# A change to a kernel

A Trainium2 kernel in raw Bass. Each change is traced through the code before it is run; then its result is given, and at the end why.

## The inputs

From the reference program:

~~~python
D_MODEL = 1024
BATCH = 1
SEQ = 1024
DEPTH = 1
DEC_BATCH = 8
DEC_SEQ = 1
PAST_LEN = 8192
PAGE_SIZE = 128
EPS = 1e-6
Q_BLOCK = 128
MLA_HEADS = 8
MLA_NOPE = 64
MLA_ROPE = 32
MLA_V = 64
Q_LORA = 256
KV_LORA = 128
ROPE_BASE = 10000.0
MLA_SCALE = (MLA_NOPE + MLA_ROPE) ** -0.5
DSA_HEADS = 8
DSA_HEAD_DIM = 64
DSA_SCALE = DSA_HEAD_DIM ** -0.5
IDX_HEADS = 8
IDX_DIM = 64
IDX_TOPK_MAX = 256
REL_BUCKETS = 32
REL_MAX_DIST = 128
N_EXPERTS = 64
TOP_K = 6
N_GROUPS = 8
TOPK_GROUPS = 4
D_EXPERT = 256
D_SHARED = 256
ROUTED_SCALE = 2.5
EXPERT_BLOCK = 128
MLA_OUT = MLA_HEADS * MLA_V
DSA_OUT = DSA_HEADS * DSA_HEAD_DIM
MIX_WIDTH = MLA_OUT + DSA_OUT
IN_SIZES = (Q_LORA, KV_LORA, MLA_ROPE, DSA_OUT, DSA_OUT, DSA_OUT, IDX_HEADS * IDX_DIM, IDX_DIM, IDX_HEADS)
D_IN = Q_LORA + KV_LORA + MLA_ROPE + 3 * DSA_OUT + IDX_HEADS * IDX_DIM + IDX_DIM + IDX_HEADS
kernel_name = 'hymba_mla_dsa_moe_adaln_step'
~~~

The reference program's inputs, by name, type and shape:

~~~text
x_prompt: float32 [1, 1024, 1024]
x_sample: float32 [8, 1, 1024]
cache_mla_latent: float32 [1, 640, 128, 128]
cache_mla_krope: float32 [1, 640, 128, 32]
cache_dsa_k: float32 [1, 640, 128, 8, 64]
cache_dsa_v: float32 [1, 640, 128, 8, 64]
cache_idx_k: float32 [1, 640, 128, 64]
page_table: int32 [8, 64]
c_prompt: float32 [1, 1024]
c_sample: float32 [8, 1024]
rel_bias: float32 [32, 8]
w_ada: float32 [1, 1024, 6144]
b_ada: float32 [1, 6144]
g_attn_norm: float32 [1, 1024]
w_in: float32 [1, 1024, 2536]
g_q_lora: float32 [1, 256]
w_q_up: float32 [1, 256, 768]
g_kv_lora: float32 [1, 128]
w_kv_up: float32 [1, 128, 1024]
g_mla_qn: float32 [1, 64]
g_mla_qr: float32 [1, 32]
g_mla_kn: float32 [1, 64]
g_mla_kr: float32 [1, 32]
g_dsa_q: float32 [1, 64]
g_dsa_k: float32 [1, 64]
w_out: float32 [1, 1024, 1024]
g_ffn_norm: float32 [1, 1024]
w_router: float32 [1, 1024, 64]
b_router: float32 [1, 64]
w_e_gu: float32 [1, 64, 1024, 512]
w_e_down: float32 [1, 64, 256, 1024]
w_s_gu: float32 [1, 1024, 512]
w_s_down: float32 [1, 256, 1024]
~~~

## The kernel

This version passes the check below. Parts that the changes do not touch are left out, as marked.

~~~python
import math
from contextlib import ExitStack
import numpy as np
import concourse.bass as bass
from concourse import mybir
F32 = mybir.dt.float32
I32 = mybir.dt.int32
U32 = mybir.dt.uint32
BF16 = mybir.dt.bfloat16
ALU = mybir.AluOpType
ACT = mybir.ActivationFunctionType
AX = mybir.AxisListType
RMAX = bass.bass_isa.ReduceOp.max
P = 128
D = 1024
# ... lines 16 to 18 left out
NTOK = SEQ + NS
# ... lines 20 to 28 left out
NE, TK, NG, TKG, DE = 64, 6, 8, 4, 256
# ... lines 30 to 34 left out
NC9 = NS + 1
GRP = 64
TILE = 32
N64, N32 = 2, 4
NL = N64 + N32
NQ = -(-(NE + (NTOK * TK - NE) // GRP + -(-NTOK // GRP)) // 4) + 1
NQ += 1 - NQ % 2
LANE_ROWS = [(v // 2, GRP * (v % 2), GRP) for v in range(N64)] + [(1, GRP * (N64 - 2) + TILE * w, TILE) for w in range(N32)]
LANES = [[v for v in range(NL) if LANE_ROWS[v][0] == u] for u in range(2)]
# ... lines 44 to 46 left out
NBLK = 2 * NQ
# ... lines 48 to 123 left out
def build(nc, T):
    root = ExitStack()
    with root:
        sem_cache = {}
        def sem(name):
            if name not in sem_cache:
                sem_cache[name] = nc.alloc_semaphore(name)
            return sem_cache[name]
# ... lines 132 to 138 left out
        sb, _ = alloc(root)
        K = sb("K", [P, CONST.shape[1]])
        G = {"K": K, "c": lambda k: K[:, CONST_AT[k][0]:CONST_AT[k][0] + CONST_AT[k][1]]}
        for n in ("Aa", "Ba", "cT"):
            G[n] = sb(n, [P, KD, NC9])
        G["gate"] = sb("gate", [P, NT + 1, TK])
        G["slot"] = sb("slot", [P, NT + 1, 8], I32)
        G["expert"] = sb("expert", [NL + 1, P], I32)
        G["loads"] = sb("loads", [1, NL * NQ], I32)
        G["nblk"] = sb("nblk", [1, 2], I32)
# ... lines 149 to 153 left out
        for st in (stage_ada, stage_in, stage_prompt, stage_out, stage_dispatch, stage_routed,
                   stage_combine):
            stage_name[0] = st.__name__[6:] + "_"
            if st is stage_ada:
                weights_in = root.enter_context(ExitStack())
                G["Win"] = alloc(weights_in)[0]("Win", [P, KD, D_IN])
                G["x0"], G["s_x0"] = alloc(weights_in)[0]("x0", [P, D]), nc.alloc_semaphore("x_first")
                G["xn"] = [alloc(weights_in)[0](f"xn{i}", [P, D]) for i in range(2)]
                G["h0"] = alloc(weights_in)[0]("h0", [P, KD, P])
                G["st"], G["epst"] = alloc(weights_in)[0]("st", [P, 4, NT + 1]), alloc(weights_in)[0]("epst", [P, 1])
                G["s_tail"] = nc.alloc_semaphore("in_last_stores")
                G["s_win"] = [nc.alloc_semaphore(f"win{g}") for g in range(len(in_cols()))]
            if st is stage_prompt:
                scores_kept = root.enter_context(ExitStack())
                G["SD"] = scores_kept.enter_context(nc.sbuf_tensor("SD", [P, NS // 2, PAGE + 1], F32, side="right"))
            if st is stage_dispatch:
                weights_ex = root.enter_context(ExitStack())
                G["ex_WG"] = [alloc(weights_ex)[0](f"exWG{i}", [P, KD, 2 * DE]) for i in range(4)]
                G["s_wg"] = [nc.alloc_semaphore(f"wg_first{i}") for i in range(4)]
# ... lines 173 to 178 stand in the diff
            if st is stage_out:
                G["z"] = root.enter_context(nc.sbuf_tensor("out_z", [P, NT + 1 - ZOUT, D], F32, side="right"))
                logits_kept = root.enter_context(ExitStack())
                for n, shape in (("lg", [P, NT + 1, NE]), ("hWG", [P, KD, 2 * DE]), ("hWD", [P, 2, D]), ("hT", [P, KD, P]), ("br", [P, NE])):
                    G[n] = logits_kept.enter_context(nc.sbuf_tensor("kept_" + n, shape, F32, side="right"))
                G["s_hwg"], G["s_hwd"], G["s_br"] = (nc.alloc_semaphore("kept_" + n) for n in ("wg", "wd", "br"))
                G["z_out"] = logits_kept.enter_context(nc.sbuf_tensor("z_out", [P, ZOUT, D], F32, side="right"))
            with ExitStack() as ctx:
                st(nc, T, G, sem, *alloc(ctx))
            if st is stage_in:
                weights_in.close()
                nc.clear_and_free_semaphores(G["s_win"] + [G["s_x0"]])
            if st is stage_prompt:
                nc.clear_and_free_semaphores([G["s_tail"]])
            if st is stage_prompt:
                scores_kept.close()
            if st is stage_dispatch:
                logits_kept.close()
                nc.clear_and_free_semaphores([G["s_hwg"], G["s_hwd"], G["s_br"]])
            if st is stage_out:
                G["keep"].close()
                nc.clear_and_free_semaphores(G["s_wo"] + G["s_mix"])
# ... lines 201 to 206 stand in the diff
def serial(eng, s):
    n = [0]
    def link(ins):
        n[0] += 1
        ins.then_inc(s, 1)
        eng.wait_ge(s, n[0])
    return link
def stage_ada(nc, T, G, sem, sb, ps):
    K, c = G["K"], G["c"]
    cs = sb("cs", [NC9, D])
    sc = sb("sc", [NC9, D])
    cT = G["cT"]
    W = [sb(f"Wada{i}", [P, 2048]) for i in range(KD)]
    mod = sb("mod", [P, 512])
# ... lines 221 to 223 left out
    one = sb("one", [P, KD * NC9])
    pt, pg, pm, pb = ps("pt"), ps("pg"), ps("pm"), ps("pb")
    s_k, s_c, s_w, s_b = sem("ada_const"), sem("ada_c"), [sem(f"ada_w{i}") for i in range(KD)], sem("ada_b")
    s_sc, s_cT, s_cTs, s_mm, s_mod, s_z = (sem("ada_" + n) for n in ("silu", "cT", "cTs", "mm", "mod", "z"))
    s_tr, s_gt, s_v = sem("ada_tr"), sem("ada_gt"), sem("ada_v")
    px = [ps("px0"), ps("px1")]
    x, xn, h0, st, epst = G["x0"], G["xn"], G["h0"], G["st"], G["epst"]
    s_ss, s_rt, s_rd, s_xn, s_xt = (sem("ada_x" + n) for n in ("ss", "rt", "rd", "n", "t"))
    with nc.Block() as block:
        @block.sync
        def _(sp):
            sp.dma_start(K[:, :], T["const"]).then_inc(s_k, 16)
            sp.dma_start(cs[0:NS, :], T["c_sample"]).then_inc(s_c, 16)
            sp.dma_start(cs[NS:NC9, :], T["c_prompt"]).then_inc(s_c, 16)
            sp.dma_start(gr[:, :], T["g_attn_norm"][0].rearrange("(k p) -> k p", p=P)).then_inc(s_c, 16)
            sp.dma_start(x[:, :], T["x_prompt"][0, 0:P, :]).then_inc(G["s_x0"], 16)
            for k in range(KD):
                if k == 4:
                    sp.wait_ge(s_xn, 1)
                    sp.dma_start(x[:, :], T["x_prompt"][0, P:2 * P, :]).then_inc(G["s_x0"], 16)
                sp.dma_start(W[k][:, :], T["w_ada"][0, k * P:(k + 1) * P, 0:2048]).then_inc(s_w[k], 16)
                if k == 0:
                    sp.wait_ge(s_z, 1)
                    for j in range(4):
                        sp.dma_start(badd[32 * j:32 * j + NC9, :], T["b_ada"][:, 512 * j:512 * j + 512].to_broadcast([NC9, 512])).then_inc(s_b, 16)
            sp.wait_ge(s_xn, 2)
            sp.dma_start(x[:, :], T["x_prompt"][0, 2 * P:3 * P, :]).then_inc(G["s_x0"], 16)
        @block.scalar
        def _(act):
            act.wait_ge(s_c, 48)
            act.activation(sc[:, :], cs[:, :], ACT.Sigmoid).then_inc(s_sc, 1)
            act.wait_ge(s_z, 1)
            for t in range(2):
                act.wait_ge(G["s_x0"], 16 * (t + 1))
                act.activation(xn[t][:, :], x[:, :], ACT.Square, accum_out=st[:, 0, t:t + 1]).then_inc(s_ss, 1)
                act.wait_ge(s_ss, t + 1)
                act.activation(st[:, 1, t:t + 1], st[:, 0, t:t + 1], ACT.Sqrt, scale=1.0 / D, bias=epst[:, 0:1]).then_inc(s_rt, 1)
                act.wait_ge(s_rd, t + 1)
                act.activation(xn[t][:, :], x[:, :], ACT.Copy, scale=st[:, 2, t:t + 1]).then_inc(s_xn, 1)
            act.wait_ge(s_w[KD - 2], 16)
            for (a, b), s in list(zip(in_cols(), G["s_win"]))[0:2]:
                act.dma_start(G["Win"][:, :, a:b], T["w_in"][0, :, a:b].rearrange("(k p) n -> p k n", p=P)).then_inc(s, 16)
        @block.tensor
        def _(pe):
            pe.wait_ge(s_k, 16)
            pe.wait_ge(s_sc, 2)
            for k in range(KD):
                m = pe.transpose(pt[:, k * NC9:(k + 1) * NC9], sc[:, k * P:(k + 1) * P], c("ident")[0:NC9, 0:NC9])
            m.then_inc(s_cT, 1)
            pe.transpose(pg[:, 0:KD], gr[:, :], c("ident")[0:KD, 0:KD]).then_inc(s_gt, 1)
            pe.wait_ge(s_cTs, 1)
            pe.wait_ge(s_z, 1)
            for k in range(KD):
                pe.wait_ge(s_w[k], 16)
                for j in range(4):
                    m = pe.matmul(pm[32 * j:32 * j + NC9, :], cT[:, k, :], W[k][:, 512 * j:512 * j + 512], start=(k == 0), stop=(k == KD - 1))
                if k == 3:
                    pe.wait_ge(s_xn, 1)
                    for z in range(KD):
                        tx = pe.transpose(px[z // 4][:, (z % 4) * P:(z % 4 + 1) * P], xn[0][:, z * P:(z + 1) * P], c("ident"))
                    tx.then_inc(s_xt, 1)
            m.then_inc(s_mm, 1)
            pe.wait_ge(s_mod, 1)
            for z in range(4):
                m = pe.transpose(pb[:, z * P:(z + 1) * P], mod[:, z * P:(z + 1) * P], c("ident"))
            m.then_inc(s_tr, 1)
        @block.vector
        def _(dve):
# ... lines 292 to 295 left out
            dve.sem_inc(s_z, 1)
# ... lines 297 to 300 left out
            dve.tensor_copy(cT[:, :, :].rearrange("p k n -> p (k n)"), pt[:, 0:KD * NC9]).then_inc(s_cTs, 1)
            dve.wait_ge(s_gt, 1)
            link(dve.tensor_copy(gT[:, :], pg[:, 0:KD]))
            for t in range(2):
                dve.wait_ge(s_rt, t + 1)
                dve.reciprocal(st[:, 2, t:t + 1], st[:, 1, t:t + 1]).then_inc(s_rd, 1)
            dve.wait_ge(s_b, 16 * 4)
            dve.wait_ge(s_mm, 1)
            dve.tensor_tensor(mod[:, :], pm[:, :], badd[:, :], ALU.add).then_inc(s_mod, 1)
            half = lambda j: pb[:, :].rearrange("p (z j r) -> p j z r", z=4, j=4)[:, j:j + 2, :, 0:NC9]
# ... lines 311 to 314 left out
            link(dve.tensor_tensor(G["Aa"][:, :, :], G["Aa"][:, :, :], gT[:, :].unsqueeze(2).to_broadcast([P, KD, NC9]), ALU.mult))
            dve.wait_ge(s_xt, 1)
            for k in range(KD):
                m = dve.tensor_scalar(h0[:, k, :], px[k // 4][:, (k % 4) * P:(k % 4 + 1) * P], G["Aa"][:, k, NS:NC9], G["Ba"][:, k, NS:NC9],
# ... lines 319 to 327 left out
def stage_in(nc, T, G, sem, sb, ps):
    c = G["c"]
    NTT = NT + 1
# ... lines 331 to 337 left out
    pr = [sb(f"pr{i}", [P, D_IN]) for i in range(3)]
    st, epst = G["st"], G["epst"]
# ... lines 340 to 358 left out
    s_ss, s_rs, s_xn, s_t, s_h, s_p, s_e, s_eps, s_b, s_w2, s_v = (
        sem("in_" + n) for n in ("ss", "rstd", "xn", "t", "h", "p", "evac", "eps", "b", "weights", "v"))
    s_x, s_wc, s_cs = sem("in_x"), G["s_win"], [sem("in_cs0"), sem("in_cs1")]
    s_o, s_qT, s_ckT, s_q, s_root, s_rooted, s_rows, s_tT, s_te, s_rd, s_vc = (
# ... lines 363 to 368 stand in the diff
        @block.sync
        def _(sp):
            def load(t):
                if t < 3 or t >= NTT:
# ... lines 373 to 386 left out
            for step in range(NTT + 2):
# ... lines 388 to 390 left out
                if t < NTT:
                    if t >= 2:
                        sp.wait_ge(s_rows, t - 1)
# ... lines 394 to 398 left out
                sp.wait_ge(s_rows, t + 1)
# ... lines 400 to 408 left out
                done = s_o if t < NTT - 1 else G["s_tail"]
# ... lines 410 to 413 left out
                sp.dma_start(T["wi"][rs, :], p_[0:R, C_WI:C_WI + H]).then_inc(done, 16)
                sp.dma_start(T["vm"][rs, :], vm[k][0:R, :]).then_inc(done, 16)
                sp.dma_start(T["vd"][rs, :], p_[0:R, C_VD:C_VD + 512]).then_inc(done, 16)
                if order[t] == NT:
# ... lines 418 to 423 stand in the diff
                sp.dma_start(T["kmT"][:, :, ts].rearrange("h d s -> d h s"), tq[0:QK, 8:16, 0:R]).then_inc(done, 16)
                sp.dma_start(T["tdT"][:, :, ts].rearrange("h d s -> d h s"), td[:, :, 0:R]).then_inc(done, 16)
                if t < NTT - 1:
                    sp.wait_ge(s_o, 16 * (11 * (t + 1) + 3 * (NT in order[0:t + 1])))
                    sp.sem_inc(s_rd, 1)
                if t == NTT - 3:
                    for j in range(4):
# ... lines 431 to 441 stand in the diff
                if t >= NTT:
                    return
                R = R_[t]
# ... lines 445 to 450 left out
                act.activation(xn[t % 2][0:R, :], x[0:R, :], ACT.Square, accum_out=st[0:R, 0, t:t + 1]).then_inc(s_ss, 1)
                act.wait_ge(s_ss, t + 1)
                act.activation(st[0:R, 1, t:t + 1], st[0:R, 0, t:t + 1], ACT.Sqrt, scale=1.0 / D, bias=epst[0:R, 0:1]).then_inc(s_rs, 1)
                act.wait_ge(s_rs, 2 * t + 2)
                act.activation(xn[t % 2][0:R, :], x[0:R, :], ACT.Copy, scale=st[0:R, 2, t:t + 1]).then_inc(s_xn, 1)
# ... lines 456 to 476 left out
            def late_weights(k):
                act.dma_start(Win[:, :, late(k % 4)], T["w_ada"][0, k * P:(k + 1) * P, 2048:6 * D].rearrange("p (c n) -> p c n", c=8)
# ... lines 479 to 482 left out
            for step in range(NTT + 2):
# ... lines 484 to 521 left out
                    late_weights(2)
                if 0 <= t < NTT:
                    roots(t, (6,))
                take(step, 3)
# ... lines 526 to 531 stand in the diff
                if t >= NTT:
                    return
                R = R_[t]
                pe.wait_ge(s_xn, t + 1)
# ... lines 536 to 572 left out
            def turn_operands(t):
# ... lines 574 to 576 left out
                pe.wait_ge(s_rows, t + 1)
# ... lines 578 to 599 left out
            def low_rank(t):
# ... lines 601 to 605 left out
                if t >= 1:
                    pe.wait_ge(s_rows, t)
# ... lines 608 to 613 left out
            def late_modulation(k):
# ... lines 615 to 617 left out
                for b in range(2):
                    for j in range(4):
                        m = pe.matmul(pp[b][32 * j:32 * j + NC9, :], G["cT"][:, k, :], Win[:, 4 * b + j, late(k % 4)], start=(k == 0), stop=(k == KD - 1))
# ... lines 621 to 640 left out
        def _(dve):
# ... lines 642 to 671 left out
            def root_x(t):
                if t < NTT:
                    dve.wait_ge(s_rs, 2 * t + 1)
                    dve.reciprocal(st[0:R_[t], 2, t:t + 1], st[0:R_[t], 1, t:t + 1]).then_inc(s_rs, 1)
            def scale_h(t):
# ... lines 677 to 681 left out
                for k in range(KD):
                    src = pt[k // 4][:, (k % 4) * P:(k % 4) * P + R_[t]]
                    if order[t] < NT:
                        dve.tensor_scalar(hT[t % 2][:, k, :], src, G["Aa"][:, k, NS:NC9], G["Ba"][:, k, NS:NC9],
# ... lines 686 to 691 left out
            def mix(t):
# ... lines 693 to 726 left out
                dve.sem_inc(s_rows, 1)
# ... lines 728 to 734 left out
            for b in range(2):
                kept = pr[(NTT - 3) % 3]
                dve.tensor_tensor(kept[:, late(2 + b)], pp[b][:, :], kept[:, late(b)], ALU.add).then_inc(s_lmod, 1)
# ... lines 738 to 745 left out
    ctxw, sbw, _ = scoped(nc)
# ... lines 747 to 759 left out
def all_scores(nc, T, G, sem, sb, ps, U, W, FIRST, widths, at):
# ... lines 761 to 763 left out
    NP2, NQ, NKI = NS // 2, 4, 8
    NG = NP2 * NQ
# ... lines 766 to 780 left out
    idx, idxf = sb("didx", [P, NP2, NQ], I32), sb("didxf", [P, NP2, NQ])
# ... lines 782 to 789 left out
    s_pg, s_dq, s_idx, s_qt, s_qb, s_T, s_evd, s_eva, s_S, s_R, s_z, s_wx, s_wc, s_ws, s_sd = (
        sem("di_" + n) for n in ("pg", "q", "idx", "qt", "qb", "T", "evd", "eva", "S", "R", "z", "wx", "wc", "ws", "sd"))
    s_kg = [sem(f"di_k{i}") for i in range(NKI)]
    idx_rows = T["cache_idx_k"][0].rearrange("n (j s) d -> (n j) (s d)", j=NQ)
# ... lines 794 to 799 left out
    LEAD = 4
    pairs = [[LEAD + 2 * g, LEAD + 2 * g + 1] if g < 4 else [LEAD + 4 + g] for g in range(NG)]
    def halves(g):
        us = [i for n in pairs[g] for i in range(at_unit[n], at_unit[n + 1])]
# ... lines 804 to 809 left out
    with nc.Block() as block:
        @block.sync
        def _(sp):
# ... lines 813 to 829 left out
            sp.wait_ge(G["s_tail"], 16 * 19)
# ... lines 831 to 840 left out
        def _(pool):
            pool.wait_ge(s_idx, 1)
            for g in range(NG):
                if g == NFREE:
                    pool.wait_ge(G["s_tail"], 16 * 19)
                if g >= NKI:
                    pool.wait_ge(s_T, 4 * (g - NKI + 1))
                if g >= 4:
                    pool.wait_ge(s_kg[(g - 4) % NKI], 16 * ((g - 4) // NKI + 1))
                pool.indirect_dma_start(out=KI[g % NKI][:, :, :].rearrange("p s d -> p (s d)"), out_offset=None, in_=idx_rows,
                                        in_offset=bass.IndirectOffsetOnAxis(ap=idx[:, g // NQ, g % NQ:g % NQ + 1], axis=0)).then_inc(s_kg[g % NKI], 16)
        @block.tensor
        def _(pe):
# ... lines 854 to 883 left out
            def products(g):
# ... lines 885 to 891 left out
                pr = g // NQ
# ... lines 893 to 896 left out
            def weigh(g):
                pr, q = divmod(g, NQ)
# ... lines 899 to 902 left out
                z = pZ[:, h0:h0 + 256].rearrange("p (q g u w) -> p q g u w", q=2, g=NQ, u=4)
                for a in range(4):
                    m = pe.matmul(z[:, :, q, :, 2 * a:2 * a + 2], RL[g % 2][:, a * P:(a + 1) * P], WS[:, pr, :], start=True, stop=True)
                m.then_inc(s_z, 1)
# ... lines 907 to 921 left out
            pe.wait_ge(G["s_tail"], 16 * 19)
            turns(0, range(4))
            for g in range(NG):
                early, late = halves(g)
# ... lines 926 to 930 left out
                for i in late:
# ... lines 932 to 936 left out
        def _(act):
# ... lines 938 to 960 left out
            for g in range(NG):
                early, late = halves(g)
# ... lines 963 to 969 left out
                if g >= 2:
                    act.wait_ge(s_z, g - 1)
                act.activation(RL[g % 2][:, :], pS[:, :], ACT.Relu, scale=IDX ** -0.5).then_inc(s_R, 1)
                for i in late:
                    relu(i)
        @block.vector
        def _(dve):
# ... lines 977 to 979 left out
            link(dve.tensor_scalar(idxf[:, :, :], pagef[:, :].unsqueeze(2).to_broadcast([P, NP2, NQ]), float(NQ), None, ALU.mult))
            link(dve.tensor_tensor(idx[:, :, :], idxf[:, :, :], c("iota")[:, 0:NQ].unsqueeze(1).to_broadcast([P, NP2, NQ]), ALU.add))
# ... lines 982 to 1003 left out
            dve.wait_ge(G["s_tail"], 16 * 19)
# ... lines 1005 to 1033 left out
            def take(pr):
                dve.wait_ge(s_z, NQ * (pr + 1))
# ... lines 1036 to 1052 left out
            for g in range(NG):
                hs = [2 * n + a for n in pairs[g - 1] for a in range(2)] if g else []
                if g % NQ == 1 and g > NQ:
                    take(g // NQ - 1)
# ... lines 1057 to 1062 left out
            for n in pairs[NG - 1]:
# ... lines 1064 to 1077 left out
def attend(nc, T, G, sem, sb, ps, U, X, thr, FIRST, widths, at):
# ... lines 1079 to 1129 left out
    def evacuated(eng, upto):
        if dve_upto[upto]:
            eng.wait_ge(s_evd, dve_upto[upto])
        if upto - dve_upto[upto]:
            eng.wait_ge(s_eva, upto - dve_upto[upto])
    with nc.Block() as block:
# ... lines 1136 to 1177 left out
        def _(pool):
            once = serial(pool, s_zp)
            def values(k):
                pr, a, b = chunks[k]
                w = b - a
                pool.wait_ge(s_zd, k + 1)
                once(pool.tensor_tensor(zB[:, 0:w, 1, :], zB[:, 0:w, 0, :], zrow[:, pr, a:b].unsqueeze(2).to_broadcast([P, w, 16]), ALU.mult))
                pool.tensor_tensor(zB[:, 0:w, 0, :], zB[:, 0:w, 0, :], zpos[:, a:b].unsqueeze(2).to_broadcast([P, w, 16]), ALU.mult).then_inc(s_zb, 1)
            pool.memset(open_row[:, 0:SEQ - P], 0.0).then_inc(s_row, 1)
            pool.tensor_copy(open_row[:, SEQ - P:SEQ], c("causal")).then_inc(s_row, 1)
            pool.wait_ge(s_row, 2)
            pool.wait_ge(s_bi, 16)
            for i in range(NT):
                if i >= 1:
                    pool.wait_ge(s_nm, 16 * i)
                if i >= FIRST:
                    pool.wait_ge(s_fin, i - FIRST + 1)
                w = min(2 * P, widths[i])
                m = U[:, at[i] + widths[i] - w:at[i] + widths[i]] if i >= FIRST else open_row[:, SEQ - w:SEQ]
                pool.tensor_tensor(mb[:, :, 2 * P - w:2 * P], bias[:, :, 2 * P - w:2 * P],
                                   m.unsqueeze(1).to_broadcast([P, H, w]), ALU.add).then_inc(s_mb, 1)
                for n in range(8 * i, 8 * i + 8):
                    if 0 <= n - CHUNK0 < len(chunks):
                        values(n - CHUNK0)
# ... lines 1202 to 1285 left out
        def evac(eng, n, dve):
            for x in range(gfirst[n], gfirst[n + 1]):
                if on_dve[x] == dve:
                    a, b0, cnt, _ = groups[x]
                    eng.wait_ge(s_T, x + 1)
                    if n >= 2:
                        eng.wait_ge(s_O, n - 1)
                    dst = PT[n % 2][a][:, b0:b0 + cnt, :].rearrange("p a q -> p (a q)")
                    if dve:
                        eng.tensor_copy(dst, pT[x % 2][:, 0:cnt * P]).then_inc(s_evd, 1)
                    else:
                        eng.activation(dst, pT[x % 2][:, 0:cnt * P], ACT.Copy).then_inc(s_eva, 1)
# ... lines 1298 to 1484 left out
def sample_mla(nc, T, G, sem, sb, ps, pagef, X, W, thr, FIRST, widths, at):
# ... lines 1486 to 1528 left out
    (s_in, s_idx, s_v, s_pp, s_qt, s_T, s_ev, s_KN, s_sq, s_red, s_add, s_z, s_zi,
# ... lines 1530 to 1553 left out
    for pr in range(NP2):
# ... lines 1555 to 1583 left out
        pr, r = divmod(u, per)
        return [(pr - 1, k) for k in steps if k == r] if pr else []
    with nc.Block() as block:
        @block.sync
        def _(sp):
# ... lines 1589 to 1594 left out
            sp.wait_ge(s_z, 1)
# ... lines 1596 to 1620 left out
        def _(pool):
# ... lines 1622 to 1627 left out
            pool.sem_inc(s_z, 1)
# ... lines 1629 to 1759 left out
        def _(act):
# ... lines 1761 to 1797 left out
            for u, (pr, ch, k, cnt) in enumerate(uses):
                evac(u + 1)
                if k >= 0:
                    for a in range(cnt):
# ... lines 1802 to 1811 left out
                        if i is not None and tau in COUNT_AT:
# ... lines 1813 to 1818 left out
        def _(dve):
# ... lines 1820 to 1896 left out
            def search(fc, tau):
# ... lines 1898 to 1909 left out
                if tau == 15 and upper(fc) is not None:
# ... lines 1911 to 2017 left out
def stage_out(nc, T, G, sem, sb, ps):
# ... lines 2019 to 2021 left out
    mod = {n: (sb("r_" + n, [P, D]), sb("rs_" + n, [NS, D])) for n in ("ga", "sf", "cf")}
# ... lines 2023 to 2027 left out
    junk, st, epst = sb("ojunk", [P, D]), sb("ost", [P, 3, NT + 1]), sb("oeps", [P, 1])
# ... lines 2029 to 2051 left out
    s_m, s_mt, s_mte, s_y, s_x1, s_ss, s_rt, s_h, s_ht, s_hte, s_r, s_lg, s_v, s_z, s_mi = (sem("ou_" + n) for n in names)
    s_in, s_xi, s_st = G["s_mix"], [sem("ou_xi0"), sem("ou_xi1")], [sem("ou_s0"), sem("ou_s1")]
# ... lines 2054 to 2056 left out
    with nc.Block() as block:
        @block.sync
        def _(sp):
            def gate_rows():
                sp.dma_start(mod["ga"][0][:, :], T["mod"][NS:NC9, 2 * D:3 * D].to_broadcast([P, D])).then_inc(s_ga, 16)
                sp.dma_start(mod["ga"][1][:, :], T["mod"][0:NS, 2 * D:3 * D]).then_inc(s_ga, 16)
            def constants():
                for j, n in ((3, "sf"), (4, "cf")):
                    sp.dma_start(mod[n][0][:, :], T["mod"][NS:NC9, j * D:(j + 1) * D].to_broadcast([P, D])).then_inc(s_m, 16)
                    sp.dma_start(mod[n][1][:, :], T["mod"][0:NS, j * D:(j + 1) * D]).then_inc(s_m, 16)
# ... lines 2067 to 2105 left out
        def _(pool):
            def key(j):
                if j >= 4:
                    pool.wait_ge(s_sj, j - 3)
                pool.indirect_dma_start(out=KS[j % 4][:, :], out_offset=None, in_=k_rows,
                                        in_offset=bass.IndirectOffsetOnAxis(ap=grow[:, j:j + 1], axis=0)).then_inc(s_k[j], 16)
            def value(j):
                pool.indirect_dma_start(out=VS[j % 8][:, :], out_offset=None, in_=v_rows,
                                        in_offset=bass.IndirectOffsetOnAxis(ap=grow[:, j:j + 1], axis=0)).then_inc(s_vg[j // 8], 16)
            pool.wait_ge(s_w[1], 16)
            for j in range(4):
                key(j)
            pool.wait_ge(s_m, 96)
            for j in range(8):
                value(j)
            for j in range(4, 16):
                key(j)
            pool.wait_ge(s_sc, 1)
            pool.partition_all_reduce(bias[:, :, :].rearrange("p j h -> p (j h)"), S[:, :, :].rearrange("p j h -> p (j h)"), P, RMAX).then_inc(s_top, 1)
            pool.wait_ge(s_pv, 1)
            for j in range(8, 16):
                value(j)
# ... lines 2128 to 2211 left out
        def _(act):
# ... lines 2213 to 2216 left out
            def ht(t, R):
                act.wait_ge(s_h, t + 1)
                R2 = P if t == NT else R
                act.dma_start(T["h2"][t * P:t * P + R2, :], h2[t % 2][0:R2, :]).then_inc(s_st[t % 2], 16)
# ... lines 2221 to 2229 left out
            act.wait_ge(s_z, 1)
            for t, R in tiles():
# ... lines 2232 to 2244 left out
                act.activation(junk[0:R, :], z_tile(G, t)[0:R, :], ACT.Square, accum_out=st[0:R, 0, t:t + 1]).then_inc(s_ss, 1)
                act.wait_ge(s_ss, t + 1)
                act.activation(st[0:R, 1, t:t + 1], st[0:R, 0, t:t + 1], ACT.Sqrt, scale=1.0 / D, bias=epst[0:R, 0:1]).then_inc(s_rt, 1)
# ... lines 2248 to 2251 left out
            act.wait_ge(s_st[0], 16 * 5)
            act.wait_ge(s_st[1], 16 * 4)
        @block.vector
        def _(dve):
            link = serial(dve, s_v)
            link(dve.memset(epst[:, :], EPS))
            dve.sem_inc(s_z, 1)
# ... lines 2259 to 2319 left out
            def norm_rows():
                dve.wait_ge(s_m, 96)
                A = mod["cf"]
# ... lines 2323 to 2327 left out
            for t, R in tiles():
                a = 0 if t < NT else 1
                if t >= 2:
                    dve.wait_ge(s_st[t % 2], 16 * (t // 2))
# ... lines 2332 to 2335 left out
                for n in range(2):
# ... lines 2337 to 2348 left out
                    link(dve.tensor_tensor(z_tile(G, t)[0:R, sl], pY[n][0:R, :], mod["ga"][a][0:R, sl], ALU.mult))
# ... lines 2350 to 2356 left out
                link(dve.reciprocal(st[0:R, 2, t:t + 1], st[0:R, 1, t:t + 1]))
                link(dve.scalar_tensor_tensor(out=h2[t % 2][0:R, :], in0=z_tile(G, t)[0:R, :], scalar=st[0:R, 2, t:t + 1], in1=mod["cf"][a][0:R, :],
                                              op0=ALU.mult, op1=ALU.mult))
                dve.tensor_tensor(h2[t % 2][0:R, :], h2[t % 2][0:R, :], mod["sf"][a][0:R, :], ALU.add).then_inc(s_h, 1)
# ... lines 2361 to 2378 left out
def stage_dispatch(nc, T, G, sem, sb, ps):
    c, lg = G["c"], G["lg"]
    NTT = NT + 1
# ... lines 2382 to 2386 left out
    SC, BI, S1, tot, car, pre = (borrow(2, NTT * NE * x, NTT * NE, NTT) for x in range(6))
# ... lines 2388 to 2392 left out
    eb, nq = sb("geb", [P, NL + 1]), sb("gnq", [P, 1])
    reach, first = sb("greach", [P, NL]), sb("gfirst", [P, NL])
# ... lines 2395 to 2397 left out
    cut, back, place, lane = sb("gcut", [P, NL]), sb("gback", [P, 2]), sb("gplace", [P, NTT, 8]), sb("glane", [P, NTT, 8])
# ... lines 2399 to 2415 left out
    s_sv, s_ls, s_ix, s_k = (sem("gd_" + n) for n in ("sv", "list", "ix", "k"))
# ... lines 2417 to 2424 left out
    with nc.Block() as block:
        @block.sync
        def _(sp):
# ... lines 2428 to 2432 left out
            sp.dma_start(gf[:, :], T["mod"][NS:NC9, 5 * D:6 * D].to_broadcast([P, D])).then_inc(s_hm, 16)
            sp.dma_start(gfs[:, :], T["mod"][0:NS, 5 * D:6 * D]).then_inc(s_hm, 16)
# ... lines 2435 to 2444 left out
            for v in range(NL):
                sp.dma_start(G["loads"][0:1, v * NQ:(v + 1) * NQ], G["expert"][v:v + 1, 0:NQ]).then_inc(s_m, 16)
            sp.dma_start(G["nblk"][0:1, 0:1], G["expert"][NL:NL + 1, 0:1]).then_inc(s_m, 16)
            sp.wait_ge(s_m, 16 * (NL + 1))
            expert = [sp.value_load(G["loads"][0:1, v * NQ:v * NQ + 1], min_val=0, max_val=NE - 1) for v in range(4)]
            for v in (2, 0, 1, 3):
# ... lines 2451 to 2458 stand in the diff
        def _(act):
            act.activation(SC[:, :, :], lg[:, :, :], ACT.Sigmoid).then_inc(s_sg, 1)
            def take_gu(m):
                R = rows(m)
# ... lines 2463 to 2487 left out
        def _(pool):
            for m in range(NTT):
                R = rows(m)
                pool.wait_ge(s_hsg, 2 * m + 2)
                pool.tensor_tensor(sg[m % 2][0:R, :], sg[m % 2][0:R, :], gu[m % 2][0:R, 0:DE], ALU.mult).then_inc(s_ha1, 1)
                pool.wait_ge(s_ha1, m + 1)
                if m >= 2:
                    pool.wait_ge(s_hat, m - 1)
                pool.tensor_tensor(av[m % 2][0:R, :], sg[m % 2][0:R, :], gu[m % 2][0:R, DE:2 * DE], ALU.mult).then_inc(s_ha, 1)
            pool.wait_ge(s_ls, 1)
            for u in range(2):
                pool.tensor_copy(G["ex_ix"][u][:, :], G["list"][:, u:u + 1]).then_inc(s_ix, 1)
                pool.wait_ge(s_ix, u + 1)
                pool.sem_inc(s_k, 1)
                pool.indirect_dma_start(out=G["ex_X"][u][:, :], out_offset=None, in_=T["h2"],
                                        in_offset=bass.IndirectOffsetOnAxis(ap=G["ex_ix"][u][:, 0:1], axis=0)).then_inc(G["s_rows"][u], 16)
        @block.tensor
        def _(pe):
# ... lines 2506 to 2545 left out
            def heads():
                pe.wait_ge(s_eb, 1)
                pe.transpose(pE[0:NL + 1, :], eb[:, :], c("ident")).then_inc(s_et, 1)
# ... lines 2549 to 2568 left out
        def _(dve):
# ... lines 2570 to 2629 left out
            link(dve.tensor_copy(f(pre)[:, 0:512], pC[:, :]))
            link(dve.tensor_copy(f(pre)[:, 512:W], pD))
# ... lines 2632 to 2678 left out
            for v in range(NL):
                link(dve.tensor_scalar(reach[:, v:v + 1], nq[:, :], float(v if v < N64 else v - N64), c("part"), ALU.mult, ALU.add))
            inside, here = S2[:, 0:NL, :], SV[:, 0:NL, :]
            each = lambda v: v.unsqueeze(1).to_broadcast([P, NL, NE])
            at = reach[:, :].unsqueeze(2).to_broadcast([P, NL, NE])
            for x, (a, b) in enumerate(((0, N64), (N64, NL))):
# ... lines 2685 to 2692 left out
            link(dve.tensor_reduce(eb[:, 0:NL], here, AX.X, ALU.add))
            link(dve.tensor_scalar(first[:, :], first[:, :], 1.0, c("row0"), ALU.min, ALU.subtract))
            link(dve.tensor_scalar(first[:, :], first[:, :], 0.0, None, ALU.max))
            link(dve.scalar_tensor_tensor(out=eb[:, 0:NL], in0=first[:, :], scalar=float(NE), in1=eb[:, 0:NL], op0=ALU.mult, op1=ALU.add))
            link(dve.tensor_copy(eb[:, NL:NL + 1], nq[:, :]))
# ... lines 2698 to 2703 left out
            link(dve.tensor_tensor(SV[:, :, :], pre[:, :, :], car[:, :, :], ALU.add))
# ... lines 2705 to 2740 left out
            for t in range(NTT):
# ... lines 2742 to 2748 left out
                if t == 5:
                    dve.wait_ge(s_et, 1)
                    dve.tensor_copy(G["expert"][:, :], pE[0:NL + 1, :]).then_inc(s_ex, 1)
# ... lines 2752 to 2759 left out
def stage_routed(nc, T, G, sem, sb, ps):
    c, pre = G["c"], "ex_"
    GU0, Y0, XT0 = 4, 7, 7
    WG = G["ex_WG"] + [sb(f"{pre}WG{i}", [P, KD, 2 * DE]) for i in range(4, NL)]
    WD = [sb(f"{pre}WD{i}", [P, 2, D]) for i in range(NL)]
    X = G["ex_X"]
    XT = [sb(f"{pre}XT{i}", [P, KD, P]) for i in range(2)]
    sg = [sb(f"{pre}sg{i}", [P, DE]) for i in range(2)]
    av = [sb(f"{pre}av{i}", [P, DE]) for i in range(2)]
    AT = [sb(f"{pre}AT{i}", [P, 2, P]) for i in range(2)]
    Y = [sb(f"{pre}Y{i}", [P, D]) for i in range(2)]
    ix = G["ex_ix"]
    pX, pG, pA, pY = [ps(pre + "pX0"), ps(pre + "pX1")], [ps(pre + "pG0"), ps(pre + "pG1")], ps(pre + "pA"), [ps(pre + "pY0"), ps(pre + "pY1")]
    names = ("ix", "xt", "xe", "gu", "sg", "a1", "a", "at", "ate", "y", "ye", "k")
# ... lines 2774 to 2781 stand in the diff
    every = lambda t, step, k: t[:, :].rearrange("p (r k) -> p k r", k=step)[:, k, :]
    out = T["yblk"]
    def run(eng, pair):
        used = eng.value_load(G["nblk"][0:1, 0:1], min_val=0, max_val=NQ)
        with eng.Fori(0, NQ // 2) as i:
            for q in range(1, 3):
                with eng.If(i * 2 + q < used):
                    pair(i, q)
    with nc.Block() as block:
        @block.sync
        def _(sp):
            def weights(i, j):
                load = [sp.value_load(G["loads"][0:1, bass.ds(i * 2 + (v * NQ + j), 1)], min_val=0, max_val=2 * NE - 1) for v in range(NL)]
                for u in range(2):
                    for m, (used, landed) in enumerate(((s_gh, s_w), (s_gu, s_wb))):
                        sp.wait_ge(used, i * 4 + (2 * j + u + 3))
                        for v in LANES[u]:
                            rows = T["w_e_gu"][0, bass.ds(load[v] % NE, 1)].rearrange("a (p k) n -> p (a k) n", p=P)
                            sp.dma_start(WG[v][:, half(m), :], rows[:, half(m), :],
                                         cond=load[v] >= NE, bounds_check="skip_entire_dma").then_inc(landed[v], 16)
                for v in range(NL):
                    sp.wait_ge(s_y, i * 8 + (4 * j + 2 * LANE_ROWS[v][0] + 5))
                    sp.dma_start(WD[v][:, :, :], T["w_e_down"][0, bass.ds(load[v] % NE, 1)].rearrange("a (p k) n -> p (a k) n", p=P),
                                 cond=load[v] >= NE, bounds_check="skip_entire_dma").then_inc(s_wd[v], 16)
            expert = [sp.value_load(G["loads"][0:1, v * NQ:v * NQ + 1], min_val=0, max_val=NE - 1) for v in range(NL)]
            for v in range(4, NL):
                sp.dma_start(WG[v][:, :, :], T["w_e_gu"][0, bass.ds(expert[v], 1)].rearrange("a (p k) n -> p (a k) n", p=P)).then_inc(s_wg0[v], 16)
            for v in range(NL):
                sp.dma_start(WD[v][:, :, :], T["w_e_down"][0, bass.ds(expert[v], 1)].rearrange("a (p k) n -> p (a k) n", p=P)).then_inc(s_wd0[v], 16)
            run(sp, weights)
        @block.gpsimd
        def _(pool):
            def fetch(b):
                pool.indirect_dma_start(out=X[b][:, :], out_offset=None, in_=T["h2"],
                                        in_offset=bass.IndirectOffsetOnAxis(ap=ix[b][:, 0:1], axis=0)).then_inc(s_x[b], 16)
            def gather_next(i, q):
                for u in range(2):
                    ahead = 2 * q + 2 + u
                    pool.wait_ge(s_xt, i * 8 + (2 * (ahead - 2) + 2 + XT0))
                    pool.tensor_copy(ix[u][:, :], G["list"][:, bass.ds(i * 4 + ahead, 1)]).then_inc(s_ix, 1)
                    pool.wait_ge(s_ix, i * 4 + (ahead + 1))
                    pool.sem_inc(s_k, 1)
                    fetch(u)
            pool.sem_inc(s_ix, 2)
            gather_next(0, 0)
            run(pool, gather_next)
        @block.tensor
        def _(pe):
# ... lines 2830 to 2838 left out
            def pair(i, q):
# ... lines 2840 to 2868 left out
                def down(u, n):
                    if n == 0:
                        pe.wait_ge(s_ate, n0 + u + 1 + 1)
                        for v in LANES[u]:
                            if first:
                                pe.wait_ge(s_wd0[v], 16)
# ... lines 2875 to 2894 left out
        def _(act):
            act.sem_inc(s_ye, 2)
            act.sem_inc(s_ate, 1)
            for u in range(2):
                act.dma_start(T["pad"][u:u + 1, :], c("iota")[0:1, :]).then_inc(s_st[u], 16)
            def pair(i, q):
# ... lines 2901 to 2909 left out
                def take_y(u, n):
                    act.wait_ge(s_y, (n0 + u) * 2 + n + 1 + Y0)
                    if n == 0:
                        act.wait_ge(s_st[u], (i * 2 + q) * 16 + 16)
# ... lines 2914 to 2920 left out
                for u in range(2):
                    act.wait_ge(s_ye, (n0 + u) * 2 + 2 + 2)
                    act.dma_start(out.rearrange("(t p) d -> t p d", p=P)[bass.ds(n0 + u, 1)].rearrange("a p d -> p (a d)"),
                                  Y[u][:, :]).then_inc(s_st[u], 16)
# ... lines 2925 to 2927 left out
        def _(dve):
# ... lines 2929 to 2937 left out
            def pair(i, q):
# ... lines 2939 to 2945 left out
                for u in range(2):
                    for n in range(2):
                        dve.wait_ge(s_xt, i * 8 + (4 * q + 4 + 2 * u + n + 1 + XT0))
                        dve.wait_ge(s_gu, n0 + u + 1 + GU0)
# ... lines 2950 to 2962 stand in the diff
    order = list(enumerate(tiles()[ZOUT:] + tiles()[0:ZOUT]))
    NV = 2
    G["z_out"] = sb("cz", [P, ZOUT, D])
    s_zl = sem("cb_zl")
# ... lines 2967 to 2979 left out
    s_m, s_v, s_w, s_p, s_t, s_a, s_z, s_o = (sem("cb_" + n) for n in ("m", "v", "w", "p", "t", "a", "z", "o"))
    s_ev, s_ep = [sem(f"cb_ev{i}") for i in range(NE_)], [sem(f"cb_ep{i}") for i in range(NE_)]
    y_p, y_s = T["o0"][0], T["o1"].rearrange("b s d -> (b s) d")
    with nc.Block() as block:
        @block.sync
        def _(sp):
            for i, x in enumerate((SV, GT)):
                sp.dma_start(flat(x), T["p"][i * P:(i + 1) * P, 0:(NT + 1) * NE]).then_inc(s_g, 16)
# ... lines 2988 to 2993 stand in the diff
            for i, (t, R) in order[:-1]:
                sp.wait_ge(s_z, i + 1)
                sp.dma_start(token_rows(y_p, y_s, t), z_tile(G, t)[0:R, :]).then_inc(s_o, 16)
            i, (t, R) = order[-1]
            for n in range(2):
                sp.wait_ge(s_z, i + n + 1)
                sp.dma_start(token_rows(y_p, y_s, t)[:, halves[n]], z_tile(G, t)[0:R, halves[n]]).then_inc(s_o, 16)
# ... lines 3001 to 3006 stand in the diff
                    pool.wait_ge(s_a, i - NE_ + 1)
                for k in list(range(NV, TK)) + list(range(NV)):
                    pool.indirect_dma_start(out=E[i % NE_][0:R, k, :], out_offset=None, in_=T["yblk"],
                                            in_offset=bass.IndirectOffsetOnAxis(ap=G["slot"][0:R, t, k:k + 1], axis=0)
                                            ).then_inc((s_ev if k < NV else s_ep)[i % NE_], 16)
        @block.scalar
        def _(act):
            for i, (t, R) in order:
                if i >= 2:
                    act.wait_ge(s_p, i - 1)
                act.wait_ge(s_gt, 1 + min(j for j, (a, b) in enumerate(parts) if a <= t < b))
                for k in range(NV, TK):
                    a = act.activation(W[i % 2][0:R, k - NV, 0:R], c("ident")[0:R, 0:R], ACT.Copy, scale=G["gate"][0:R, t, k:k + 1])
                a.then_inc(s_w, 1)
        @block.tensor
        def _(pe):
            for i, (t, R) in order:
                pe.wait_ge(s_w, i + 1)
                pe.wait_ge(s_ep[i % NE_], 16 * (TK - NV) * (i // NE_ + 1))
                if i >= 2:
                    pe.wait_ge(s_t, i - 1)
                for n in range(2):
                    for k in range(NV, TK):
                        m = pe.matmul(pS[i % 2][n][0:R, :], W[i % 2][0:R, k - NV, 0:R], E[i % NE_][0:R, k, n * 512:(n + 1) * 512],
                                      start=(k == NV), stop=(k == TK - 1))
                    if n == 0 and i == NT:
                        m.then_inc(s_half, 1)
                m.then_inc(s_p, 1)
        @block.vector
        def _(dve):
# ... lines 3037 to 3046 left out
            for i, (t, R) in order:
# ... lines 3048 to 3053 left out
                if i == NT:
                    dve.wait_ge(s_zl, 16 * ZOUT)
                    for n, h in enumerate(halves):
# ... lines 3057 to 3059 left out
                        dve.tensor_tensor(z_tile(G, t)[0:R, h], z_tile(G, t)[0:R, h], a[:, h], ALU.add).then_inc(s_z, 1)
# ... lines 3061 to 3071 left out
                dve.tensor_tensor(z_tile(G, t)[0:R, :], z_tile(G, t)[0:R, :], a, ALU.add).then_inc(s_z, 1)
# ... lines 3073 to 3078 left out
_SCRATCH = {"mod": (NC9, 6 * D), "p": (NTOK, D_IN), "wi": (NTOK, H), "vm": (NTOK, 512), "vd": (NTOK, 512), "qm": (NTOK, H * QK),
# ... lines 3080 to 3086 left out
    arrays, T = {}, {}
# ... lines 3088 to 3090 left out
        T[name] = nc.dram_tensor(f"in_{name}", a.shape, mybir.dt.from_np(a.dtype), kind="ExternalInput").ap()
# ... lines 3092 to 3096 left out
        T[name] = nc.dram_tensor(f"s_{name}", shape, F32).ap()
# ... lines 3098 to 3102 left out
~~~

## The check

Each version is built for the chip and then run in the instruction-level simulator with its race detector on. The run must end, and the outputs must be finite and agree with the reference within bounds. A version can fail by a data race, a semaphore race, a deadlock, NaN or inf, wrong values, a read of memory that it has not written, or a refusal by the build. The simulator fills memory that was never written with NaN and refuses most reads of bytes that still belong to an earlier tile.

## Change 1, to the kernel above

~~~diff
--- before.py
+++ after.py
@@ -173,6 +173,7 @@
                 G["ex_X"] = [alloc(weights_ex)[0](f"exX{i}", [P, D]) for i in range(2)]
                 G["ex_ix"] = [alloc(weights_ex)[0](f"exix{i}", [P, 1], I32) for i in range(2)]
                 G["s_rows"] = [nc.alloc_semaphore(f"ex_rows{i}") for i in range(2)]
+                G["s_st"], G["s_stored"] = [nc.alloc_semaphore(f"ex_st{i}") for i in range(2)], nc.alloc_semaphore("ex_stored")
             if st is stage_prompt:
                 G["keep"] = root.enter_context(ExitStack())
                 G["s_wo"], G["s_mix"] = ([nc.alloc_semaphore(f"{n}{i}") for i in range(2)] for n in ("out_first_w", "out_first_m"))
@@ -201,6 +202,8 @@
             if st is stage_routed:
                 weights_ex.close()
                 nc.clear_and_free_semaphores(G["s_wg"] + G["s_rows"])
+            if st is stage_combine:
+                nc.clear_and_free_semaphores(G["s_st"] + [G["s_stored"]])
             nc.clear_and_free_semaphores(list(sem_cache.values()))
             nc.all_engine_barrier()
             sem_cache.clear()
@@ -363,6 +366,10 @@
         sem("mx_" + n) for n in ("o", "qT", "ckT", "q", "root", "rooted", "rows", "tT", "te", "stored", "vm"))
     s_lw, s_lm, s_lb, s_lmod = [sem(f"late_w{i}") for i in range(4)], sem("late_mm"), sem("late_bias"), sem("late_mod")
     late = lambda q: slice(512 * q, 512 * q + 512)
+    def late_store(eng, b):
+        for j in range(4):
+            a = 2048 * (b + 1) + 512 * j
+            eng.dma_start(T["mod"][:, a:a + 512], pr[(NTT - 3) % 3][32 * j:32 * j + NC9, late(2 + b)]).then_inc(G["s_tail"], 16)
     NROOT = 7
     xp, xs = T["x_prompt"][0], T["x_sample"].rearrange("b s d -> (b s) d")
     with nc.Block() as block:
@@ -418,6 +425,9 @@
                     sp.dma_start(T["qm"][rs, :], qm[k][0:R, :, :].rearrange("p h d -> p (h d)")).then_inc(done, 16)
                     sp.dma_start(T["qd"][rs, :], qkd[k][0:R, 0:512]).then_inc(done, 16)
                     sp.dma_start(T["p"][rs, :], p_[0:R, :]).then_inc(done, 16)
+                if t == NTT - 1:
+                    sp.wait_ge(s_lmod, 1)
+                    late_store(sp, 0)
                 sp.wait_ge(s_te, 8 * t + 8)
                 ts = rs
                 sp.dma_start(T["qmT"][:, :, ts].rearrange("h d s -> d h s"), tq[0:QK, 0:8, 0:R]).then_inc(done, 16)
@@ -431,11 +441,6 @@
                         for b in range(2):
                             a = 2048 * (b + 1) + 512 * j
                             sp.dma_start(pr[t % 3][32 * j:32 * j + NC9, late(b)], T["b_ada"][:, a:a + 512].to_broadcast([NC9, 512])).then_inc(s_lb, 16)
-            for b in range(2):
-                sp.wait_ge(s_lmod, b + 1)
-                for j in range(4):
-                    a = 2048 * (b + 1) + 512 * j
-                    sp.dma_start(T["mod"][:, a:a + 512], pr[(NTT - 3) % 3][32 * j:32 * j + NC9, late(2 + b)]).then_inc(G["s_tail"], 16)
         @block.scalar
         def _(act):
             def norm_x(t):
@@ -526,6 +531,8 @@
                 if step == NTT - 1:
                     late_weights(3)
                 take(step, 4)
+            act.wait_ge(s_lmod, 2)
+            late_store(act, 1)
         @block.tensor
         def _(pe):
             def turn_h(t):
@@ -2451,8 +2458,7 @@
                 if v == 0:
                     sp.wait_ge(s_lt, 1)
                 if v == 1:
-                    for u in range(2):
-                        sp.wait_ge(G["s_rows"][u], 16)
+                    sp.wait_ge(s_ix, 2)
                 sp.dma_start(G["ex_WG"][v][:, :, :], T["w_e_gu"][0, bass.ds(expert[v], 1)].rearrange("a (p k) n -> p (a k) n", p=P)).then_inc(G["s_wg"][v], 16)
             sp.wait_ge(s_zs, 16 * (ZOUT + 3))
         @block.scalar
@@ -2774,8 +2780,8 @@
     s_ix, s_xt, s_xe, s_gu, s_sg, s_a1, s_a, s_at, s_ate, s_y, s_ye, s_k = (sem(pre + n) for n in names)
     s_w, s_wd = ([sem(f"{pre}{n}{i}") for i in range(NL)] for n in ("w", "wd"))
     s_x = G["s_rows"]
-    s_st = [sem(f"{pre}st{i}") for i in range(2)]
-    s_z, s_wd0 = sem(pre + "z"), [sem(f"{pre}wd_first{i}") for i in range(NL)]
+    s_st = G["s_st"]
+    s_wd0 = [sem(f"{pre}wd_first{i}") for i in range(NL)]
     s_wg0 = G["s_wg"] + [sem(f"{pre}wg_first{i}") for i in range(4, NL)]
     s_gh, s_wb = sem(pre + "gu_half"), [sem(f"{pre}w_low{i}") for i in range(NL)]
     half = lambda m: slice(4 * m, 4 * m + 4)
@@ -2950,13 +2956,6 @@
                         take_x(u, n)
             pair(0, 0)
             run(dve, pair)
-    with nc.Block() as block:
-        @block.sync
-        def _(sp):
-            pairs = sp.value_load(G["nblk"][0:1, 0:1], min_val=1, max_val=NQ)
-            for u in range(2):
-                sp.wait_ge(s_st[u], pairs * 16 + 16)
-            sp.sem_inc(s_z, 1)
 def stage_combine(nc, T, G, sem, sb, ps):
     c = G["c"]
     NE_ = 3
@@ -2988,6 +2987,10 @@
             sp.dma_start(flat(slotf), T["p"][2 * P:3 * P, 0:8 * (NT + 1)]).then_inc(s_g, 16)
             sp.dma_start(gf[:, :], T["mod"][NS:NC9, 5 * D:6 * D].to_broadcast([P, D])).then_inc(s_m, 16)
             sp.dma_start(gfs[:, :], T["mod"][0:NS, 5 * D:6 * D]).then_inc(s_m, 16)
+            pairs = sp.value_load(G["nblk"][0:1, 0:1], min_val=1, max_val=NQ)
+            for u in range(2):
+                sp.wait_ge(G["s_st"][u], pairs * 16 + 16)
+            sp.sem_inc(G["s_stored"], 1)
             sp.wait_ge(s_p, 1)
             for t in range(ZOUT):
                 sp.dma_start(G["z_out"][:, t, :], T["x1"][t * P:(t + 1) * P, :]).then_inc(s_zl, 16)
@@ -3001,6 +3004,7 @@
             sp.wait_ge(s_o, 16 * (NT + 2))
         @block.gpsimd
         def _(pool):
+            pool.wait_ge(G["s_stored"], 1)
             for i, (t, R) in order:
                 if i >= NE_:
                     pool.wait_ge(s_p, i - NE_ + 1)
~~~

### Trace

**Step 1. Hunks in order.**
- build, line 173: adds `G["s_st"]` (two semaphores) and `G["s_stored"]`, allocated before stage_dispatch.
- build, line 201: clears those three after stage_combine.
- stage_in, helper: `late_store(eng, b)`, four stores of `pr[(NTT-3)%3]` into `T["mod"]`, on `s_tail`.
- stage_in, sync: b=0 stores move ahead of the last tile's `s_te` wait; the tail loop goes.
- stage_in, scalar: waits `s_lmod` 2, then issues the b=1 stores.
- stage_dispatch: the wait before the `ex_WG[1]` load becomes `s_ix` 2.
- stage_routed: `s_st` comes from G; `s_z` and the closing Block that waited for the Y stores go.
- stage_combine: sync takes over that wait and signals `s_stored`; gpsimd waits for it before its gathers.

**Step 2. Semaphore lifetime.** `s_st` was in `sem_cache`, so it was cleared at the end of stage_routed. Could the clear now meet flying increments? The new clear stands under `if st is stage_combine`, and sync in that stage first waits `pairs * 16 + 16` on each of the two. `s_stored` gets one increment and one wait of 1 by gpsimd, inside the block. G has `"st"` but no other printed `"s_st"`; stage_out's `s_st` is a local list.

**Step 3. s_tail count.** The last tile is not the sample tile: the waits for 19 fit 11 stores plus 8 of `T["mod"]`. Now sync issues 11 + 4 and scalar 4, still 19. The consumers in stage_prompt wait for `16 * 19`, the whole sum. The DMA page of the Trainium skill says that partial values of a shared semaphore prove nothing about one transfer, while the full count shows that all have landed. Two issuing queues therefore change nothing.

**Step 4. Can sync's earlier wait deadlock stage_in?** NTT = 9. At t = 8 sync now waits `s_lmod` 1 before `s_te` 72. The first `s_lmod` increment is the vector add on `pp[0]` and `kept[:, late(0)]`. That needs the bias loads, which sync issued at t = 6, and the late products, which need weights issued by scalar. What might need sync's remaining work? `sp.sem_inc(s_rd, 1)` happens only for t < 8, so the last one precedes this point. The three delayed stores increment `s_tail`, on which no printed line in stage_in waits. The vector lines before the add are left out; any wait there on sync is likely on earlier sync work. No cycle appears.

Scalar's `wait_ge(s_lmod, 2)` stands after its whole step loop, so nothing of scalar is held behind it.

**Step 5. Data of late_store.** Rows `32*j..32*j+9`, columns 1024–1535 for b=0 and 1536–2047 for b=1, of `pr[0]`, width 2536. Each b is written by one vector add carrying the increment: b=0 gives 1, b=1 gives 2. Sync reads b=0 after 1 and scalar reads b=1 after 2. One engine makes both increments, so value 1 cannot mean the second add. `pr[0]` served t = 6; tiles 7 and 8 use `pr[1]` and `pr[2]`, so nothing overwrites it in the stage. After the stage the bytes are given back with stores in flight, as the b=0/b=1 stores already were, and the same `s_tail` total guards their reuse. `pr`, `NTT` and `late` are all defined above the helper. A plain store on the scalar queue is legal: the DMA page lists SP and ACT for plain DMAs.

**Step 6. The dispatch wait.** Old: both gathers landed. New: `s_ix` 2. Gpsimd makes two copies, each with `then_inc(s_ix, 1)`, and waits `u + 1` after each, so 2 means that both list columns are in `ex_ix`. Does the load of `ex_WG[1]` or `[3]` touch something that a gather still uses? The gathers read `T["h2"]` and `ex_ix[u]` and write `ex_X[u]`, all separate allocations from `ex_WG`. Borrowed scratch in `ex_WG[1]` and `ex_WG[3]` is ordered by sync's own wait on `s_lt` 1, which stands before its wait on `s_ix` 2. The body of `borrow` is left out; landing of a gather adds no vector ordering in any case.

Sync no longer waits on `G["s_rows"]` in this stage. `G["s_rows"]` survives to stage_routed. There `gather_next(0,0)` rewrites `ix[0]` only after `s_xt` 9, a count over transposes of `X`. The tensor engine's wait on `s_x` before those transposes is in lines left out, but in stage_routed gathers were always consumed through that semaphore.

**Step 7. Stage_routed without its tail.** Which transfers may fly at its end? Weight loads belong to executed pairs and are consumed there. Gathers run one pair ahead: after pair p, blocks 2p+2 and 2p+3 are fetched, and vector in pair p waits `s_xt` at `4*q + 4 + 2*u + n + 1`, which are the transposes of just those blocks. So they are consumed. What remains is the last Y stores, counted by `s_st`. The old `s_z` had only its increment among the printed lines.

**Step 8. Count in combine.** Scalar issues one pad store per u (16) and one Y store per pair. Pairs are pair(0,0) plus every `i*2+q < used`, so `used` in all. For used = 1: 32 = 1*16 + 16. For the largest, NQ (odd): `i*2+q` reaches NQ-1, total NQ*16 + 16. `nblk` is a root tile, so it is still there for the value_load.

**Step 9. Ordering and deadlock in combine.** Sync signals `s_stored` before `sp.wait_ge(s_p, 1)`; gpsimd gathers after it, tensor raises `s_p` from those. No cycle. `yblk` is read only by gpsimd's gathers, all behind `pool.wait_ge(G["s_stored"], 1)`.

**Step 10. Y bytes under combine's early writes.** Sync loads SV, GT, slotf, gf, gfs before the wait, while Y may still be read. Routed's left stack: 64 + 8 KiB in weights_ex, then WG 32, WD 48, XT 8, sg/av/AT 6 KiB; Y starts about 166 KiB above the globals. Combine's visible tiles: cz (ZOUT × 4 KiB), E 72, W 4, gf and gfs 8, SV and GT about 4.5 KiB. Even with several more [P, D] tiles this ends near 120 KiB. Lines 2967–2979 are left out, but E fills only behind `s_stored` and cz only behind `s_p`. An overlap is not shown by the printed lines.

**Step 11. Forecast.** No certain fault was found. The riskiest access is the gather of `yblk` after the removed block, closed by `pool.wait_ge(G["s_stored"], 1)`; second is the early reuse of Y's bytes, which the space sum keeps apart. The version is expected to pass; a data race on Y would be the likeliest miss.

Verdict before the run: it passes the check (chance of passing: 86 in 100).

### Result

The version passed the check.

## Why change 1 passed

A near version failed with a semaphore race:

~~~text
SemaphoreRace: Pool (I-23599) clears semaphore 100:ex_st0 from 464 to 0 but is not ordered after these increments of it, which may then land after it:
  Activation (I-23338) (incremented it to 464)
~~~

From that version to this one (the hunks that bear on the fault; 5 others are left out):

~~~diff
--- before.py
+++ after.py
@@ -174,4 +174,5 @@
                 G["ex_ix"] = [alloc(weights_ex)[0](f"exix{i}", [P, 1], I32) for i in range(2)]
                 G["s_rows"] = [nc.alloc_semaphore(f"ex_rows{i}") for i in range(2)]
+                G["s_st"], G["s_stored"] = [nc.alloc_semaphore(f"ex_st{i}") for i in range(2)], nc.alloc_semaphore("ex_stored")
             if st is stage_prompt:
                 G["keep"] = root.enter_context(ExitStack())
@@ -202,4 +203,6 @@
                 weights_ex.close()
                 nc.clear_and_free_semaphores(G["s_wg"] + G["s_rows"])
+            if st is stage_combine:
+                nc.clear_and_free_semaphores(G["s_st"] + [G["s_stored"]])
             nc.clear_and_free_semaphores(list(sem_cache.values()))
             nc.all_engine_barrier()
@@ -2775,6 +2781,6 @@
     s_w, s_wd = ([sem(f"{pre}{n}{i}") for i in range(NL)] for n in ("w", "wd"))
     s_x = G["s_rows"]
-    s_st = [sem(f"{pre}st{i}") for i in range(2)]
-    s_z, s_wd0 = sem(pre + "z"), [sem(f"{pre}wd_first{i}") for i in range(NL)]
+    s_st = G["s_st"]
+    s_wd0 = [sem(f"{pre}wd_first{i}") for i in range(NL)]
     s_wg0 = G["s_wg"] + [sem(f"{pre}wg_first{i}") for i in range(4, NL)]
     s_gh, s_wb = sem(pre + "gu_half"), [sem(f"{pre}w_low{i}") for i in range(NL)]
@@ -2951,5 +2957,4 @@
             pair(0, 0)
             run(dve, pair)
-    G["s_st"], G["s_stored"] = s_st, s_z
 def stage_combine(nc, T, G, sem, sb, ps):
     c = G["c"]
~~~

The easiest place to break is the life of the Y-store semaphores. The change removes stage_routed's closing Block, so the stage now ends with Y stores possibly in flight on `s_st`. Had `s_st` stayed in `sem_cache`, `nc.clear_and_free_semaphores(list(sem_cache.values()))` would clear it there.

The near version did that: `s_st = [sem(f"{pre}st{i}") for i in range(2)]`, merely handed on by `G["s_st"], G["s_stored"] = s_st, s_z`. Its message shows Pool clearing `ex_st0` from 464 to 0, unordered after the Activation increment that reached 464. 464 is 16 for the pad store plus 28 × 16, so 28 pairs ran. Likely that increment belongs to the last Y store; the message gives only I-23338.

Here the semaphores come from `nc.alloc_semaphore(f"ex_st{i}")` in build and are cleared under `if st is stage_combine`. Before that, sync passes `sp.wait_ge(G["s_st"][u], pairs * 16 + 16)`, the full sum. `pool.wait_ge(G["s_stored"], 1)` also keeps the `yblk` gathers behind it.

The rule is the message's: a clear must be ordered after every earlier increment, which may otherwise land after it. That only the full count shows all data landed is the DMA page's.

On a chip. No chip run of this version is shown, and a pass in the simulator leaves that open.

The trace in hindsight. The forecast was right. Step 2 decided it: it saw that `sem_cache` would have cleared `s_st` at the end of stage_routed and that the new clear stands behind the full wait. Step 8's count agrees with the message: 28 × 16 + 16 = 464.

Step 7 is false in one quote: "waits `s_xt` at `4*q + 4 + 2*u + n + 1`" drops `i * 8` and `XT0`. For pair(0, 0), u = 0, n = 0 the value is 12, against 5 as quoted. Its conclusion about blocks 2p+2 and 2p+3 stands.

Steps 4, 6 and 10 leaned on left-out lines, Step 10's end "near 120 KiB" most, since `ZOUT` and several tiles are unprinted. The pass settles these doubts for the checker: no deadlock in stage_in, no race on Y's bytes.

To carry over. When a wait for outstanding stores moves into a later stage, check that their semaphore is not in the set cleared at the earlier stage's end, and that its new clear follows a wait for the full count.
